# A change to a kernel

A Trainium2 kernel in raw Bass. Each change is traced through the code before it is run; then its result is given, and at the end why.

## The inputs

From the reference program:

~~~python
D_MODEL = 1024
BATCH = 1
SEQ = 256
DEPTH = 2
HGRN_HEADS = 8
HGRN_EXPAND = 128
HGRN_VDIM = 128
HGRN_KEY_WIDTH = HGRN_HEADS * HGRN_EXPAND
HGRN_VAL_WIDTH = HGRN_HEADS * HGRN_VDIM
HGRN_SCALE = HGRN_EXPAND ** -0.5
CHUNK = 64
F_MIN = 1e-6
CONV_CH = D_MODEL
CONV_K = 3
D_FF = 2816
N_EXPERTS = 8
TOP_K = 2
EPS = 1e-6
N_DENSE = (DEPTH + 1) // 2
N_MOE = DEPTH // 2
IN_SPLITS = (HGRN_KEY_WIDTH, HGRN_KEY_WIDTH, HGRN_VAL_WIDTH, HGRN_VAL_WIDTH,
             CONV_CH, CONV_CH, CONV_CH, D_MODEL, D_MODEL)
IN_WIDTH = sum(IN_SPLITS)
DEPTH_2 = 4
N_MIXERS = 3
N_HYENA = (DEPTH_2 + 2) // 3
N_ATTN = (DEPTH_2 + 1) // 3
N_POOL = DEPTH_2 // 3
HY_ORDER = 2
HY_SHORT = 3
HY_EMB = 33
HY_BANDS = (HY_EMB - 1) // 2
HY_FW = 64
HY_INNER = 2
HY_TARGET = 1e-2
HY_FAST_PCT = 0.3
HY_SLOW_PCT = 1.5
HY_MIN_DECAY = math.log(HY_TARGET) / HY_SLOW_PCT
HY_MAX_DECAY = math.log(HY_TARGET) / HY_FAST_PCT
HEAD_DIM = 64
N_HEADS = D_MODEL // HEAD_DIM
N_KV = N_HEADS // 4
WINDOW = 128
def setup_inputs(seed=0):
    out = dict(first_inputs(seed))
    for name, value in second_inputs(seed + 1).items():
        if name != "x":
            out[name + "_2"] = value
    return out
def setup_inputs(seed=0):
    import zlib
    import numpy as np
    out = dict(_drawn_inputs(seed))
    spreads = {}
    factors = {'lower_bounds': 3.55,
     'norm_mix_2': 2.992,
     'hy_b_in_2': 4.079,
     'hy_conv_b_2': 3.91,
     'hy_f_b1_2': 3.917,
     'hy_f_freq_2': 8.0,
     'at_q_gain_2': 8.0,
     'at_k_gain_2': 8.0,
     'at_sink_2': 8.0,
     'pl_b_2': 3.997,
     'pl_scale_2': 38.231,
     'norm_ffn_2': 4.029,
     'hy_b_out_2': 4.496,
     'rel_table_2': 3.459}
    for name, (base, spread) in spreads.items():
        noise = np.random.default_rng([zlib.crc32(name.encode()), seed]).standard_normal(out[name].shape)
        drawn = base * np.exp(spread * noise) if base else spread * noise
        out[name] = jnp.asarray(drawn.astype(out[name].dtype))
    for name, factor in factors.items():
        out[name] = (out[name] * factor).astype(out[name].dtype)
    return out
~~~

## The kernel

This version passes the check below. Parts that the changes do not touch are left out, as marked.

~~~python
import math
from contextlib import ExitStack, nullcontext
import numpy as np
import concourse.bass as bass
from concourse import mybir
F32 = mybir.dt.float32
F32R = mybir.dt.float32r
I32 = mybir.dt.int32
U8 = mybir.dt.uint8
ALU = mybir.AluOpType
ACT = mybir.ActivationFunctionType
AX = mybir.AxisListType
D = 1024
L = 256
T8 = 8
DFF = 2816
CAP = 128
# ... lines 18 to 20 left out
NSPLIT = 4
# ... lines 22 to 33 left out
    at, out = 0, {}
# ... lines 35 to 52 left out
        self.sem, self.when, self.bank_of, self.before = sem, {}, {}, {}
# ... lines 54 to 58 left out
        self.panels = dict.fromkeys(("pe", "act", "dve"), 0)
        self.fed = dict.fromkeys(("act", "dve"), 0)
    def up(self, name, *event):
        self.count[name] += 1
        if event:
            self.when[event] = (self.sem[name], self.count[name])
        return self.sem[name], 1
    def land(self, name, *event):
        self.count[name] += 16
        if event:
            self.when[event] = (self.sem[name], self.count[name])
        return self.sem[name], 16
    def note(self, name, *event):
        self.when[event] = (self.sem[name], self.count[name])
    def at(self, *event):
        assert event in self.when or self.counting, event
        return self.when.get(event) or (None, 0)
    def own(self, name):
        return self.sem[name], self.count[name]
# ... lines 78 to 82 left out
        self.before[group], self.owner[b] = self.owner[b], group
        self.bank_of[group] = b
        return b
    def release(self, *group):
        self.held.discard(self.bank_of[group])
# ... lines 88 to 91 left out
    reciprocal = memset = dma_start = wait_ge = copy_predicated = tensor_reduce = tensor_tensor_scan = op
# ... lines 93 to 101 left out
        self.X = sb("X", [128, T8, L])
        self.HX = sb("HX", [128, 2, T8, L], F32R)
# ... lines 104 to 108 left out
        self.ident = sb("ident", [128, 128])
# ... lines 110 to 113 left out
        self.epst = self.lbt[:, 34:35]
        self.small = sb("small", [128, 256])
        self.qkg = sb("qkg", [128, 2])
        self.hsb = sb("hsb", [128, L])
        self.work = sb("work", [128, WORK])
# ... lines 119 to 126 left out
        self.SELR = rounded("SELR", 8, [128, 2, 2, 128])
        self.HXB = rounded("HXB", 6, [128, 2, T8, L])
        self.rs = sb("rs", [128, L])
        self.rst = self.lbt[:, 32:34]
        self.over = sb("over", [128, 1], I32)
        self.psum = [ctx.enter_context(nc.psum_tensor(f"ps{i}", [128, 512], F32)) for i in range(8)]
        self.sq = self.buf8(11)
        self.wide_rs = self.rs[:, :].unsqueeze(1).to_broadcast([128, 2, L])
    def buf(self, i, n=1):
        return self.work[:, i * BUF:(i + n) * BUF]
    def buf8(self, i):
        return self.buf(i).rearrange("p (t n) -> p t n", t=T8)
    def col(self, name, i=0):
        c = COLS[name] + i
        return self.par[:, c:c + 1]
def kview(w, c0, c1, k0=0, k1=None):
# ... lines 143 to 158 left out
        for part in (1, 0, 2, 4, 6, 5, 7, 3, 8):
# ... lines 160 to 176 left out
    for part in (4, 0, 5, 1, 2, 3):
# ... lines 178 to 191 left out
        for off, kt, n, src in panels[i]:
# ... lines 193 to 214 left out
    hi = m.whi[:, i % NSPLIT, 0:n].bitcast(F32)
# ... lines 216 to 233 left out
def pe_take(e, k, m, *group):
    b = k.bank(*group)
    if k.before[group]:
        e.wait_ge(*k.at("free", *k.before[group]))
    return m.psum[b]
def pe_hold(e, k, m, *group):
    o = pe_take(e, k, m, *group)
    k.held.add(k.bank_of[group])
    return o
def ps(k, m, *group):
    return m.psum[k.bank_of.get(group, 0)]
# ... lines 245 to 255 left out
def pe_gemm(e, k, m, s, name, x, cols, fresh=None, after=None):
    for j in cols:
        i = pe_panel(e, k, m)
        w = weights(m, i, 8, 256)
        o = pe_take(e, k, m, "g", s, name, j)
        pe_weights_still(e, k, o[:, 0:L], w, 0, x, 0, 8, 0, fresh=fresh)
        fresh = None
        pe_weights_still(e, k, o[:, L:2 * L], w, 128, x, 0, 8, 0).then_inc(*k.up("mm", "g", s, name, j))
        k.note("mm", "used", i)
        if after:
            after(j)
# ... lines 267 to 278 left out
def act_rstd(e, k, m, s, rstd):
    e.wait_ge(*k.at("sums", s))
    o = ps(k, m, "sum", s)
    e.activation(rstd, o[:, 0:L], ACT.Ln, bias=m.epst[:, 0:1], scale=1.0 / D).then_inc(*k.up("act", "free", "sum", s))
    e.wait_ge(*k.own("act"))
    e.activation(rstd, rstd, ACT.Exp, scale=-0.5).then_inc(*k.up("act", "rstd", s))
def pe_last_sums(e, k, m, s, whole=True):
    o = pe_take(e, k, m, "sum", s)
    e.wait_ge(*k.at("sq sum", s))
    i = e.matmul(o[:, 0:L], m.ones[:, :], m.sq[:, 0, :], start=True, stop=whole)
    for c in () if whole else (6, 7):
        e.wait_ge(*k.at("sq", s, c))
        i = e.matmul(o[:, 0:L], m.ones[:, :], m.sq[:, c, :], start=False, stop=c == 7)
    i.then_inc(*k.up("mm", "sums", s))
# ... lines 293 to 304 left out
def dve_scale(e, k, m, s, c, h, rstd, gain):
    e.wait_ge(*k.at("rstd", s))
    e.wait_ge(*k.at("x", s, c))
    e.scalar_tensor_tensor(h[:, c, :], m.X[:, c, :], gain(c), rstd, ALU.mult, ALU.mult).then_inc(*k.up("dve", "h", s, c))
def low_part(e, k, m, s, c, h, engine):
    e.wait_ge(*k.at("hh", s, c))
    hi = m.HX[:, 0, c, :].bitcast(F32)
# ... lines 312 to 321 left out
def act_ahead(e, k, m, s, c0, n, nxt):
    if nxt:
        dst, gain = nxt
        for c in range(c0, c0 + n):
            e.wait_ge(*k.at("x", s, c))
            e.activation(dst[:, 0, c, :], m.X[:, c, :], ACT.Copy, scale=gain(c)).then_inc(*k.up("act", "xh", s, c))
    act_square(e, k, m, s, c0, n)
def dve_ahead(e, k, m, s, c0, n, nxt):
    if nxt:
        dst, gain = nxt
        for c in range(c0, c0 + n):
# ... lines 333 to 338 stand in the diff
    o = ps(k, m, "g", s, name, j)[:, :].rearrange("p (a n) -> p a n", a=2)
    e.tensor_tensor(dst.rearrange("p (a n) -> p a n", a=2), o, m.wide_rs, ALU.mult).then_inc(*k.up("dve", "free", "g", s, name, j))
def pool_times_norm(e, k, m, s, name, j, x, *event):
    e.wait_ge(*k.at("free", "g", s, name, j))
    v = x.rearrange("p (a n) -> p a n", a=2)
    e.tensor_tensor(v, v, m.wide_rs, ALU.mult).then_inc(*k.up("pool", *event))
def pe_factors_down(e, k, m, s, last):
    o = pe_take(e, k, m, "down", s)
    e.wait_ge(*k.at("rstd", last))
    e.wait_ge(*k.at("ident"))
    for j in range(2):
        i = e.transpose(o[:, j * 128:j * 128 + 128], m.rs[:, j * 128:j * 128 + 128], m.ident[:, :])
    i.then_inc(*k.up("mm", "down", s))
def act_factors_down(e, k, m, s):
    e.wait_ge(*k.at("down", s))
    o = ps(k, m, "down", s)[:, 0:256].rearrange("p (j n) -> p j n", j=2)
    e.activation(m.rst.unsqueeze(2), o[:, :, 0:1], ACT.Copy).then_inc(*k.up("act", "free", "down", s))
# ... lines 356 to 360 left out
    for c0 in (0, 4):
# ... lines 362 to 393 left out
    l0, l1 = lo[:, 0:8], lo[:, 8:16]
    mx, e0, e1, sm = (m.small[:, 8 * i:8 * i + 8] for i in range(4))
# ... lines 396 to 432 left out
        mm = pe_weights_still(e, k, o[:, L:2 * L], halves[h], 128, m.HX, 0, 4, 4 * h, first=h == 0, final=h == 1)
# ... lines 434 to 436 left out
def pe_hgrn(e, k, m, s, last, l):
# ... lines 438 to 474 left out
    S, G, V = m.buf(7), m.buf(0), m.buf(4)
# ... lines 476 to 487 left out
    def norm_o(j):
        if j == 0:
            for hp in range(4):
                o = pe_take(e, k, m, "on", s, hp)
                e.wait_ge(*k.at("osq", s, hp))
                e.matmul(o[:, :], m.ones[:, :], m.buf(6)[:, hp * 512:hp * 512 + 512], start=True, stop=True).then_inc(
# ... lines 494 to 500 stand in the diff
        e.wait_ge(*k.at("queries", s))
# ... lines 502 to 511 left out
def act_hgrn(e, k, m, panels, s, last, l, nxt):
# ... lines 513 to 538 left out
        e.activation(x, x, ACT.Sigmoid, scale=-1.0).then_inc(*k.up("act", "curve", s, "f", j))
# ... lines 540 to 602 left out
    for j in range(4):
        if j == 1:
# ... lines 605 to 609 left out
            for hp in range(4):
                pv = slice(hp * 512, hp * 512 + 512)
                e.wait_ge(*k.at("free", "on", s, hp))
                e.activation(m.buf(6)[:, pv], m.buf(6)[:, pv], ACT.Exp, scale=-0.5).then_inc(*k.up("act", "ors", s, hp))
        if j in (1, 2):
            for hp in (2 * j - 2, 2 * j - 1):
                e.wait_ge(*k.at("og", s, hp))
                for c in (2 * hp, 2 * hp + 1):
                    act_high(e, k, m, m.OX[:, 0, c, :], m.buf8(2)[:, c, :], "oh", s, c)
        act_panel(e, k, m, panels)
    for j in range(4):
        act_panel(e, k, m, panels)
        e.wait_ge(*k.at("merged", s, j))
        for c in (2 * j, 2 * j + 1):
# ... lines 624 to 629 stand in the diff
        e.wait_ge(*k.at("lb"))
        e.wait_ge(*k.at("curve", s, "f", j))
        for c in (2 * j, 2 * j + 1):
            om, lb = m.lbt[:, 16 + 8 * l + c:17 + 8 * l + c], m.lbt[:, 8 * l + c:8 * l + c + 1]
            e.tensor_scalar(m.buf8(0)[:, c, :], m.buf8(0)[:, c, :], om, lb, ALU.mult, ALU.add).then_inc(*k.up("dve"))
            e.tensor_scalar(m.buf8(2)[:, c, :], m.buf8(2)[:, c, :], om, None, ALU.mult).then_inc(*k.up("dve"))
# ... lines 636 to 716 left out
    for j in range(4):
        ga, gb = m.buf(10)[:, j * 512:j * 512 + 512], m.buf(1)[:, j * 512:j * 512 + 512]
        e.wait_ge(*k.at("g", s, "proj", j))
        e.tensor_tensor(ga, ga, ps(k, m, "g", s, "proj", j)[:, :], ALU.mult).then_inc(*k.up("dve", "free", "g", s, "proj", j))
        e.wait_ge(*k.own("dve"))
        e.tensor_tensor(ga, ga, gb, ALU.add).then_inc(*k.up("dve", "merged", s, j))
        for c in (2 * j, 2 * j + 1):
            e.wait_ge(*k.at("mh", s, c))
            dve_low(e, k, m, m.HX[:, 1, c, :], m.buf8(10)[:, c, :], m.HX[:, 0, c, :], "mx", s, c)
        dve_panel(e, k, m, panels)
    dve_out(e, k, m, panels, s, nxt)
def dve_out(e, k, m, panels, s, nxt):
# ... lines 729 to 734 stand in the diff
def dve_conv(e, k, m, s, l, cs):
    vp = conv_rows(m)
    for c in cs:
        o, cc = m.buf8(5)[:, c, :], m.buf8(6)[:, c, :]
        w1, w2 = (m.col("conv_w", (l * 3 + j) * 8 + c) for j in (1, 2))
        e.wait_ge(*k.at("tap", s, c))
        e.scalar_tensor_tensor(o, vp[:, c, 1:L + 1], w1, o, ALU.mult, ALU.add).then_inc(*k.up("dve"))
        e.wait_ge(*k.own("dve"))
        e.scalar_tensor_tensor(o, vp[:, c, 2:L + 2], w2, o, ALU.mult, ALU.add).then_inc(*k.up("dve"))
        e.wait_ge(*k.own("dve"))
        e.wait_ge(*k.at("normed", s, "c", 3))
        e.tensor_tensor(cc, cc, o, ALU.mult).then_inc(*k.up("dve", "conv", s, c))
# ... lines 747 to 754 left out
    n, lo, up, (pv, gv, qv, kv) = level_views(m, i)
# ... lines 756 to 789 left out
def pe_ffn(e, k, m, s, last, after=None):
# ... lines 791 to 815 left out
def act_ffn(e, k, m, panels, s, last, nxt, after=None, sums=True):
# ... lines 817 to 825 left out
        hi = m.HID[:, 0, 2 * j:2 * j + 2, :]
# ... lines 827 to 830 left out
        for part in range(3):
# ... lines 832 to 840 left out
def dve_ffn(e, k, m, panels, s, last, nxt, after=None):
# ... lines 842 to 853 left out
        hi = m.HID[:, 0, 2 * j:2 * j + 2, :]
# ... lines 855 to 858 left out
        for part in range(3):
# ... lines 860 to 882 left out
        src = ((a["hy_f_b1_2"][f], 0), (a["hy_f_bi_2"][f, 0], 1), (a["hy_f_bi_2"][f, 1], 2), (a["hy_f_freq_2"][f], 3))
# ... lines 884 to 896 left out
def dve_feature(e, k, m, st):
# ... lines 898 to 909 left out
    for c in (C1, C2, C3):
        e.wait_ge(*k.own("dve"))
        e.scalar_tensor_tensor(u, n, -c, u, ALU.mult, ALU.add).then_inc(*k.up("dve"))
# ... lines 913 to 918 left out
def moe_views(m):
    sc = m.buf(9)[:, 1280:1536]
    names = ("lg", "io", "oh1", "oh2", "cand", "tmp", "gates", "msk", "rk")
    v = {n: sc[:, 16 * i:16 * i + 16].rearrange("p (j e) -> p j e", j=2) for i, n in enumerate(names)}
    for i, n in enumerate(("m1", "m2", "i1", "ex", "w1", "w2")):
# ... lines 924 to 929 stand in the diff
    v["Y"] = m.buf(10).rearrange("p (e n) -> p e n", e=2)
    v["sil"] = m.buf(11)[:, 0:1024].rearrange("p (a n) -> p a n", a=2)
    v["hf"] = m.buf(11)[:, 1024:2048].rearrange("p (a n) -> p a n", a=2)
    v["TX"] = [m.HX[:, p].rearrange("p t n -> p (t n)").rearrange("p (j n) -> p j n", j=2) for p in range(2)]
    return v
def twice(x):
    return x.to_broadcast([128, 2, 8])
# ... lines 937 to 959 stand in the diff
    e.matmul(o[:, 8:16], m.ones[:, :], ms[:, 0:8], start=False, stop=True)
    e.matmul(o[:, 16:24], m.ones[:, :], ms[:, 0:8], start=True, stop=False)
    e.matmul(o[:, 16:24], m.ones[:, :], ms[:, 8:16], start=False, stop=True).then_inc(*k.up("mm", "rank", s))
    pe_gather(e, k, m, v, s, 0)
    for x in range(8):
# ... lines 965 to 981 left out
        for j in range(11):
            n = pe_panel(e, k, m)
            wh, wl = weights(m, n, 2, 1024)
            for kk in range(2):
# ... lines 986 to 988 left out
                for c in range(2):
                    cs = slice(c * 512, c * 512 + 512)
# ... lines 991 to 1026 left out
def pe_gather(e, k, m, v, s, p):
    for t in range(8):
        o = pe_take(e, k, m, "ga", s, p, t)
        if t == 0:
            e.wait_ge(*k.at("places", s, p))
            e.wait_ge(*k.at("tx", s))
        for part in range(2):
            for j in range(2):
                i = e.matmul(o[:, part * L:(part + 1) * L], v["TX"][part][:, j, t * 128:t * 128 + 128],
# ... lines 1036 to 1041 stand in the diff
    mm.then_inc(*k.up("mm", "sgt", s, p))
def pe_scatter(e, k, m, v, s, p):
    e.wait_ge(*k.at("y", s, 2 * p + 1))
    e.wait_ge(*k.at("free", "sgt", s, p))
    for c2 in range(4):
        o = pe_take(e, k, m, "back", s, p, c2)
        for c in range(2):
            ch = 2 * c2 + c
            for i in range(2):
# ... lines 1051 to 1068 stand in the diff
    for x in range(8):
        p, i = divmod(x, 2)
        if x == 6:
            act_hyena_loads(e, k, m, a, 0, ("ga", s, 3, 7), ("gt free", s, 2))
# ... lines 1073 to 1099 left out
def act_turn_hidden(e, k, m, s, x, j):
# ... lines 1101 to 1104 left out
    src = ps(k, m, "tr", s, x, j)[:, 0:n].rearrange("p (a n) -> p a n", n=128)
    act_high(e, k, m, m.HT[0][:, 4 * j:4 * j + n // 128, :], src, "hidh", s, x, j)
def act_gather(e, k, m, v, s, p):
    G = m.GT[p % 2]
    for t in range(8):
        e.wait_ge(*k.at("ga", s, p, t))
        if p >= 2 and t == 0:
            e.wait_ge(*k.at("gt free", s, p - 2))
        e.activation(G[:, t, :, :], ps(k, m, "ga", s, p, t)[:, :].rearrange("p (a n) -> p a n", a=2), ACT.Copy).then_inc(
            *k.up("act", "free", "ga", s, p, t))
    k.note("act", "gt", s, p)
    e.wait_ge(*k.at("sgt", s, p))
    if p >= 2:
# ... lines 1118 to 1138 stand in the diff
        e.tensor_reduce(top, v["lg"], AX.X, ALU.max).then_inc(*k.up("dve"))
        e.wait_ge(*k.own("dve"))
        e.tensor_tensor(v["cand"], v["lg"], twice(top), ALU.is_equal).then_inc(*k.up("dve"))
# ... lines 1142 to 1144 left out
        e.tensor_reduce(v["i1"], v["cand"], AX.X, ALU.min).then_inc(*k.up("dve"))
        e.wait_ge(*k.own("dve"))
        e.tensor_tensor(oh, v["io"], twice(v["i1"]), ALU.is_equal).then_inc(*k.up("dve"))
    first_max(v["m1"], v["oh1"])
# ... lines 1149 to 1151 left out
    e.tensor_tensor(v["lg"], v["lg"], v["tmp"], ALU.add).then_inc(*k.up("dve"))
# ... lines 1153 to 1159 stand in the diff
    e.reciprocal(v["w1"], v["w1"]).then_inc(*k.up("dve"))
    e.wait_ge(*k.own("dve"))
    e.tensor_tensor(v["w2"], v["w1"], v["ex"], ALU.mult).then_inc(*k.up("dve"))
    e.wait_ge(*k.own("dve"))
    e.tensor_tensor(v["oh1"], v["oh1"], twice(v["w1"]), ALU.mult).then_inc(*k.up("dve"))
# ... lines 1165 to 1181 stand in the diff
            n = hidden_width(j)
# ... lines 1183 to 1195 left out
            if j == 1 and i == 0 and p > 0:
# ... lines 1197 to 1202 stand in the diff
                dve_turn_hidden(e, k, m, s, x, 5)
    dve_scatter(e, k, m, s, 3)
def dve_turn_hidden(e, k, m, s, x, j):
    e.wait_ge(*k.at("hidh", s, x, j))
    n = hidden_width(j)
    src = ps(k, m, "tr", s, x, j)[:, 0:n].rearrange("p (a n) -> p a n", n=128)
    hi = m.HT[0][:, 4 * j:4 * j + n // 128, :]
    dve_low(e, k, m, m.HT[1][:, 4 * j:4 * j + n // 128, :], src, hi, "free", "tr", s, x, j)
# ... lines 1211 to 1223 stand in the diff
        e.wait_ge(*k.at("back", s, p, c2))
        e.tensor_tensor(x, x, ps(k, m, "back", s, p, c2)[:, :].rearrange("p (a n) -> p a n", a=2), ALU.add).then_inc(
# ... lines 1226 to 1234 stand in the diff
def crowded_weights(m, half, kt):
    return m.buf(5 + half)[:, 0:kt * 256].rearrange("p (k n) -> p k n", k=kt)
def sp_crowded(e, k, m, a):
    for x in range(8):
        panels = a["c_experts"][x]
        for j in range(11):
            for half in range(2):
# ... lines 1242 to 1244 left out
                if j < 10:
                    for k4 in range(2):
                        src = panels[4 * (j // 2) + 2 * half + k4].rearrange("p (k n) -> p k n", k=4)
# ... lines 1248 to 1252 left out
        for j in range(4):
            for n, (k0, k1) in enumerate(((0, 8), (8, 16), (16, 22))):
# ... lines 1255 to 1260 left out
                for k2 in range(k0 // 2, k1 // 2):
                    src = panels[22 + k2].rearrange("p (k n) -> p k n", k=2)
                    e.dma_start(crowded_weights(m, 0, k1 - k0)[:, 2 * k2 - k0:2 * k2 - k0 + 2, :],
                                src[:, :, 256 * j:256 * j + 256]).then_inc(*k.land("o_w1", "o y in", x, j, n))
def pe_crowded(e, k, m):
    gb, hid, so, part = crowded_views(m)
    gates = moe_views(m)["gates"]
    H = m.buf8(7)
    e.wait_ge(*k.at("o gates"))
    for p in range(4):
        for i in range(2):
            for j in range(2):
                ge = gates[:, j, 2 * p + i:2 * p + i + 1].to_broadcast([128, 128])
# ... lines 1274 to 1305 left out
    gb, hid, so, part = crowded_views(m)
# ... lines 1307 to 1315 left out
def dve_crowded(e, k, m):
    gb, hid, so, part = crowded_views(m)
    v = moe_views(m)
    e.tensor_scalar(v["msk"], v["rk"], float(CAP) - 0.5, None, ALU.is_gt).then_inc(*k.up("o_dve"))
    e.wait_ge(*k.own("o_dve"))
    e.tensor_tensor(v["gates"], v["gates"], v["msk"], ALU.mult).then_inc(*k.up("o_dve", "o gates"))
    for x in range(8):
# ... lines 1323 to 1328 left out
        for j in range(4):
            e.wait_ge(*k.at("o y", x, j, 2))
            for c in range(2):
# ... lines 1332 to 1334 left out
                X = m.X[:, 2 * j + c, :]
# ... lines 1336 to 1344 left out
FW, BW, EVEN, ODD, KR, KI = (1, 9), (2, 10), (6, 11), (5, 4), (7, 2), (8, 1)
DECAY = (4, 8)
# ... lines 1347 to 1357 left out
def scale_columns(m, o_):
    return m.lbt[:, 36 + 8 * o_:44 + 8 * o_]
def act_hyena_loads(e, k, m, a, f, *free):
# ... lines 1361 to 1363 left out
    e.dma_start(m.buf(DECAY[f]).rearrange("p (j n) -> p j n", j=2), a["c_decay"]).then_inc(*k.land("hy_in", "hy_in", f))
def act_dft_load(e, k, m, a, s):
    e.dma_start(dft_view(m), a["c_dft"]).then_inc(*k.land("misc_in", "dft", s))
def pe_filters(e, k, m, s, f, o_):
    hs, hb, fw3 = filter_rows(m, f)
    e.wait_ge(*k.at("hy_in", f))
    e.wait_ge(*k.at("sin", 2))
    for d, x in ((0, hs), (1, hb)):
        if d:
            e.wait_ge(*k.at("backward", s))
        for j in range(2):
# ... lines 1375 to 1381 stand in the diff
    e.wait_ge(*k.at("dft", s))
    for o_ in range(2):
# ... lines 1384 to 1393 stand in the diff
            mm = e.matmul(o[:, ch:ch + 1], m.buf(FW[o_])[:, ch * 128:ch * 128 + 128], m.ones[:, 0:1], start=True, stop=True)
        mm.then_inc(*k.up("mm", "l1", s, o_))
def pe_turn_z(e, k, m, s, o_, c):
    z = m.buf8(6)
# ... lines 1398 to 1400 left out
        e.wait_ge(*k.at("z", s, 0, 2 * c + 1))
# ... lines 1402 to 1408 stand in the diff
    e.wait_ge(*k.at("free", "zt", s, o_, 1, c))
    for fr in range(2):
        for part in range(2):
            o = pe_take(e, k, m, "zf", s, o_, fr, c, part)
            for j in range(2):
                mm = e.matmul(o[:, :], dft[:, part, j, fr * 128:fr * 128 + 128],
                              m.buf(0)[:, j * 1024 + c * 512:j * 1024 + c * 512 + 512], start=j == 0, stop=j == 1)
            mm.then_inc(*k.up("mm", "zf", s, o_, fr, c, part))
def pe_back(e, k, m, s, o_, c):
    dft = dft_view(m)
    Y = (m.buf(9), m.buf(10))
    e.wait_ge(*k.at("Y part", s, o_, 2 * c + 1, 1))
    for c2 in (2 * c, 2 * c + 1):
        o = pe_take(e, k, m, "zi", s, o_, c2)
        for i in range(2):
            ch = 2 * c2 + i
            for n4 in range(4):
                fr, part = divmod(n4, 2)
# ... lines 1427 to 1429 left out
def pe_hyena(e, k, m, s, last):
# ... lines 1431 to 1444 left out
    pe_gemm(e, k, m, s, "out", m.HX, range(4), fresh=("zx", s))
def act_absolute(e, k, m, s, o_):
# ... lines 1447 to 1475 stand in the diff
        if o_ == 0:
# ... lines 1477 to 1479 left out
        e.activation(m.buf(0)[:, j * 1024 + c * 512:j * 1024 + c * 512 + 512], ps(k, m, "zt", s, o_, j, c)[:, :],
                     ACT.Copy).then_inc(*k.up("act", "free", "zt", s, o_, j, c))
def act_bias_z(e, k, m, s, f, o_, c):
    z = m.buf8(6)
    e.wait_ge(*k.at("zt", s, o_, 1, c))
    for ch in range(4 * c, 4 * c + 4):
        e.activation(z[:, ch, :], z[:, ch, :], ACT.Copy, scale=m.col("hy_f_bias_2", 16 * f + 8 * o_ + ch)).then_inc(
            *k.up("act", "zb", s, o_, ch))
def act_hyena(e, k, m, a, panels, s, last, f, nxt):
# ... lines 1489 to 1500 left out
    for j in range(12):
# ... lines 1502 to 1511 left out
        for i in range(2):
            c = 2 * j + i
            e.activation(m.buf8(4 + c // 8)[:, c % 8, :], pp[c][:, 0:L], ACT.Identity, bias=m.col("hy_conv_b_2", 24 * f + c),
                         scale=m.col("hy_conv_w_2", 72 * f + c)).then_inc(*k.up("act", "tap", s, c))
# ... lines 1516 to 1529 left out
    dec = m.buf(DECAY[f]).rearrange("p (j n) -> p j n", j=2)
# ... lines 1531 to 1541 left out
    for dst, op, name in ((even, ALU.add, "even"), (odd, ALU.subtract, "odd")):
# ... lines 1543 to 1551 left out
def dve_spectrum(e, k, m, s, o_, c):
    for fr in range(2):
# ... lines 1554 to 1556 left out
        yr, yi, m0, m1 = products(m, n, sl)
# ... lines 1558 to 1573 left out
def dve_back(e, k, m, s, o_, c):
    z, gate, rn = m.buf8(6), m.buf8(4 + o_), scale_columns(m, o_)
    for c2 in (2 * c, 2 * c + 1):
        e.wait_ge(*k.at("zi", s, o_, c2))
        o = ps(k, m, "zi", s, o_, c2)
        for i in range(2):
            ch = 2 * c2 + i
            e.wait_ge(*k.at("zb", s, o_, ch))
            e.scalar_tensor_tensor(z[:, ch, :], o[:, i * L:(i + 1) * L], rn[:, ch:ch + 1], z[:, ch, :], ALU.mult, ALU.add).then_inc(
                *k.up("dve"))
        k.note("dve", "free", "zi", s, o_, c2)
# ... lines 1585 to 1601 stand in the diff
        for i in range(2):
            c = 2 * j + i
            o = m.buf8(4 + c // 8)[:, c % 8, :]
            w = [m.col("hy_conv_w_2", (f * 3 + t) * 24 + c) for t in range(3)]
            e.wait_ge(*k.at("tap", s, c))
            e.scalar_tensor_tensor(o, pp[c][:, 1:L + 1], w[1], o, ALU.mult, ALU.add).then_inc(*k.up("dve"))
            e.wait_ge(*k.own("dve"))
            e.scalar_tensor_tensor(o, pp[c][:, 2:L + 2], w[2], o, ALU.mult, ALU.add).then_inc(*k.up("dve", "cv", s, c))
    for o_ in range(2):
# ... lines 1611 to 1636 left out
    for o_ in range(2):
# ... lines 1638 to 1649 left out
    for o_ in range(2):
# ... lines 1651 to 1769 left out
    mx, neg, den, es = attn_small(m)
# ... lines 1771 to 1782 left out
        e.activation(f, f, ACT.Exp, scale=-0.5).then_inc(*k.up("act", "hrs", s, n))
# ... lines 1784 to 1843 left out
    mx, neg, den, es = attn_small(m)
# ... lines 1845 to 2018 left out
    for c0, c1 in ((0, 4), (4, 6), (6, 7), (7, 8)):
# ... lines 2020 to 2033 left out
def pool_program(e, k, m, a):
# ... lines 2035 to 2038 left out
    pool_sums(e, k, m, "hgrn0")
# ... lines 2040 to 2047 stand in the diff
    pool_hyena(e, k, m, "hy0", "final")
# ... lines 2049 to 2065 left out
def act_program(e, k, m, a, panels):
    act_begin(e, k, m, a, panels)
    act_hgrn(e, k, m, panels, "hgrn0", "x", 0, before_ffn(m, "norm_ffn", 0))
    def features(j):
        if j in FEATURE_TURNS:
            act_feature(e, k, m, FEATURE_TURNS[j])
    def loads(j):
# ... lines 2073 to 2078 stand in the diff
    crowded(e, k, m, act_crowded)
    k.note("o_act", "o end", "o_act")
    act_dft_load(e, k, m, a, "hy0")
    for c in range(4):
        act_square(e, k, m, "moe", 2 * c, 2)
    act_final(e, k, m, "final", "moe")
# ... lines 2085 to 2095 left out
def dve_program(e, k, m, panels):
    dve_begin(e, k, m, panels)
    dve_hgrn(e, k, m, panels, "hgrn0", "x", 0, before_ffn(m, "norm_ffn", 0))
    def features(j):
        if j in FEATURE_TURNS:
# ... lines 2101 to 2107 stand in the diff
    crowded(e, k, m, dve_crowded)
    k.note("o_dve", "o end", "o_dve")
    dve_filters(e, k, m, "hy0", 0, 0)
    dve_final(e, k, m, "final", "moe")
# ... lines 2112 to 2156 left out
        panels = panel_list(a)
# ... lines 2158 to 2198 left out
def constants():
# ... lines 2200 to 2209 left out
    masks = np.zeros((128, 8, 128), np.uint8)
# ... lines 2211 to 2213 left out
    c["c_masks"] = masks
# ... lines 2215 to 2229 stand in the diff
    c["c_z"] = np.ascontiguousarray(z.T)
    t, u = np.arange(L)[None, :], np.arange(L)[:, None]
    windows = np.zeros((L, 4, L), f)
    for i, w in enumerate((2, 4, 8, 16)):
        lo, hi = np.clip(t - w // 2, 0, L), np.clip(t + w // 2 + 1, 0, L)
# ... lines 2235 to 2265 left out
~~~

## The check

Each version is built for the chip and then run in the instruction-level simulator with its race detector on. The run must end, and the outputs must be finite and agree with the reference within bounds. A version can fail by a data race, a semaphore race, a deadlock, NaN or inf, wrong values, a read of memory that it has not written, or a refusal by the build. The simulator fills memory that was never written with NaN and refuses most reads of bytes that still belong to an earlier tile.

## Change 1, to the kernel above

~~~diff
--- before.py
+++ after.py
@@ -333,6 +333,8 @@
             e.wait_ge(*k.at("xh", s, c))
             e.scalar_tensor_tensor(dst[:, 1, c, :], m.X[:, c, :], gain(c), dst[:, 0, c, :].bitcast(F32), ALU.mult, ALU.subtract).then_inc(
                 *k.up("dve", "hx", s, c))
+def routed_rows(m, c):
+    return m.buf8(7)[:, c, :], m.X[:, c, :], m.col("norm_ffn", 8 + c)
 def dve_times_norm(e, k, m, s, last, name, j, dst):
     e.wait_ge(*k.at("g", s, name, j))
     e.wait_ge(*k.at("rstd", last))
@@ -494,7 +496,17 @@
                     *k.up("mm", "on", s, hp))
     pe_gemm(e, k, m, s, "conv", m.CX, range(4), fresh=("cx", s), after=norm_o)
     pe_gemm(e, k, m, s, "proj", m.OX, range(4), fresh=("ox", s))
-    pe_gemm(e, k, m, s, "out", m.HX, range(4), fresh=("mx", s))
+    if l == 1:
+        pe_hold(e, k, m, "route", s)
+    pe_gemm(e, k, m, s, "out", m.HX, range(4), fresh=("mx", s), after=lambda j: pe_route(e, k, m, s, 2 * j - 2) if l and j else None)
+def pe_route(e, k, m, s, c0):
+    o = ps(k, m, "route", s)
+    e.wait_ge(*k.at("router"))
+    for c in (c0, c0 + 1):
+        e.wait_ge(*k.at("xg", s, c))
+        i = e.matmul(o[0:8, 0:L], moe_views(m)["rw"][:, c, :], routed_rows(m, c)[0], start=c == 0, stop=c == 7)
+    if c0 == 6:
+        i.then_inc(*k.up("mm", "route", s))
 def pe_scores(e, k, m, s, i):
     if i == 0:
         e.wait_ge(*k.at("keys", s))
@@ -624,6 +636,10 @@
             act_high(e, k, m, m.HX[:, 0, c, :], m.buf8(10)[:, c, :], "mh", s, c)
     for j in range(4):
         act_panel(e, k, m, panels)
+        if l == 1:
+            dst, x, gain = routed_rows(m, 2 * j)
+            e.wait_ge(*k.at("x", s, 2 * j))
+            e.activation(dst, x, ACT.Copy, scale=gain).then_inc(*k.up("act", "xg", s, 2 * j))
         act_ahead(e, k, m, s, 2 * j, 2, nxt)
 def dve_hgrn(e, k, m, panels, s, last, l, nxt):
     def keys(j):
@@ -729,6 +745,10 @@
     for j in range(4):
         dve_panel(e, k, m, panels)
         dve_add_x(e, k, m, s, "out", j)
+        if s == "hgrn1":
+            dst, x, gain = routed_rows(m, 2 * j + 1)
+            e.wait_ge(*k.at("x", s, 2 * j + 1))
+            e.tensor_scalar(dst, x, gain, None, ALU.mult).then_inc(*k.up("dve", "xg", s, 2 * j + 1))
         if j:
             dve_ahead(e, k, m, s, 2 * j - 2, 2, nxt)
     dve_ahead(e, k, m, s, 6, 2, nxt)
@@ -924,6 +944,7 @@
         v[n] = sc[:, 240 + 2 * i:242 + 2 * i].rearrange("p (j o) -> p j o", o=1)
     v["masks"] = sc[:, 112:128]
     v["rw"] = m.small[:, 128:192].rearrange("p (k e) -> p k e", k=8)
+    v["across"] = m.buf(9)[0:8, 0:L]
     v["iota"], v["upper"] = m.buf(9)[:, 1024:1152], m.buf(9)[:, 1152:1280]
     v["SG"] = m.buf(8)[:, 1536:2048].rearrange("p (j e n) -> p j e n", j=2, e=2)
     v["SGT"] = [m.buf(8)[:, 512 + 512 * i:1024 + 512 * i].rearrange("p (e n) -> p e n", e=2) for i in range(2)]
@@ -937,23 +958,26 @@
 def pe_moe(e, k, m, s, last):
     v = moe_views(m)
     H = m.buf8(7)
-    pe_last_sums(e, k, m, last, False)
-    o = pe_take(e, k, m, "route", s)
-    e.wait_ge(*k.at("moe consts"))
-    for j in range(2):
-        for t in range(8):
-            e.wait_ge(*k.at("h", last, t))
-            i = e.matmul(o[:, 8 * j:8 * j + 8], H[:, t, j * 128:j * 128 + 128], v["rw"][:, t, :], start=t == 0, stop=t == 7)
-    i.then_inc(*k.up("mm", "route", s))
+    pe_route(e, k, m, last, 6)
+    k.release("route", last)
     e.wait_ge(*k.at("ident"))
-    for j in range(2):
-        for c4 in range(2):
+    for c4 in range(2):
+        for j in range(2):
             o = pe_take(e, k, m, "ht", s, j, c4)
             for c in range(4):
+                e.wait_ge(*k.at("xg", last, 4 * c4 + c))
                 i = e.transpose(o[:, c * 128:c * 128 + 128], H[:, 4 * c4 + c, j * 128:j * 128 + 128], m.ident[:, :])
             i.then_inc(*k.up("mm", "ht", s, j, c4))
+    pe_last_sums(e, k, m, last, False)
+    o = pe_take(e, k, m, "logits", s)
+    e.wait_ge(*k.at("logits across", s))
+    for j in range(2):
+        i = e.transpose(o[:, 8 * j:8 * j + 8], v["across"][:, j * 128:j * 128 + 128], m.ident[0:8, 0:8])
+    i.then_inc(*k.up("mm", "logits", s))
+    pe_factors_down(e, k, m, s, last)
     o = pe_take(e, k, m, "rank", s)
     ms, upper = v["masks"], v["upper"]
+    e.wait_ge(*k.at("moe consts"))
     e.wait_ge(*k.at("msk", s))
     e.matmul(o[:, 0:8], upper, ms[:, 0:8], start=True, stop=True)
     e.matmul(o[:, 8:16], upper, ms[:, 8:16], start=True, stop=False)
@@ -1036,6 +1060,7 @@
                              m.SELR[:, j, :, :].rearrange("p e n -> p (e n)"), start=j == 0, stop=j == 1)
         i.then_inc(*k.up("mm", "ga", s, p, t))
     o = pe_take(e, k, m, "sgt", s, p)
+    e.wait_ge(*k.at("gated", s, p))
     for i in range(2):
         for j in range(2):
             mm = e.transpose(o[:, i * L + j * 128:i * L + j * 128 + 128], v["SG"][:, j, i, :], m.ident[:, :])
@@ -1051,18 +1076,23 @@
                 mm = e.matmul(o[:, c * L:(c + 1) * L], v["Y"][:, i, ch * 128:ch * 128 + 128], v["SGT"][p % 2][:, i, :],
                               start=i == 0, stop=i == 1)
         mm.then_inc(*k.up("mm", "back", s, p, c2))
+def act_router_in(e, k, m, a):
+    w = a["router_w"][0].rearrange("(k p) e -> p k e", p=128)
+    e.dma_start(moe_views(m)["rw"], w).then_inc(*k.land("misc_in", "router"))
 def act_moe(e, k, m, a, panels, s, last):
     v = moe_views(m)
     e.wait_ge(*k.at("x", last, 0))
-    e.dma_start(v["rw"], a["router_w"][0].rearrange("(k p) e -> p k e", p=128)).then_inc(*k.land("misc_in"))
     e.dma_start(v["iota"], a["c_iota"][0, :].partition_broadcast(128)).then_inc(*k.land("misc_in"))
     e.dma_start(v["upper"], a["c_upper"]).then_inc(*k.land("misc_in", "moe consts"))
-    act_rstd(e, k, m, last, m.buf(9)[:, 0:L])
-    for j in range(2):
-        for c4 in range(2):
+    e.activation(m.small[:, 192:193], m.epst[:, 0:1], ACT.Ln).then_inc(*k.up("act"))
+    act_rstd(e, k, m, last, m.rs[:, :])
+    act_factors_down(e, k, m, s)
+    e.wait_ge(*k.own("act"))
+    for c4 in range(2):
+        for j in range(2):
             e.wait_ge(*k.at("ht", s, j, c4))
             hi = v["TX"][0][:, j, c4 * 512:c4 * 512 + 512]
-            e.activation(hi, ps(k, m, "ht", s, j, c4)[:, :], ACT.Copy).then_inc(*k.up("act", "txh", s, j, c4))
+            e.activation(hi, ps(k, m, "ht", s, j, c4)[:, :], ACT.Copy, scale=m.rst[:, j:j + 1]).then_inc(*k.up("act", "txh", s, j, c4))
     e.wait_ge(*k.at("ex", s))
     e.activation(v["ex"], v["ex"], ACT.Exp).then_inc(*k.up("act", "exp", s))
     act_gather(e, k, m, v, s, 0)
@@ -1118,21 +1148,13 @@
         e.wait_ge(*k.at("back", s, p - 2, 3))
     e.activation(v["SGT"][p % 2], ps(k, m, "sgt", s, p)[:, :].rearrange("p (e n) -> p e n", e=2), ACT.Copy).then_inc(
         *k.up("act", "free", "sgt", s, p))
-def dve_moe(e, k, m, panels, s, last, gain):
+def dve_moe(e, k, m, panels, s, last):
     v = moe_views(m)
-    H = m.buf8(7)
-    for c in range(T8):
-        dve_scale(e, k, m, last, c, H, m.buf(9)[:, 0:L], gain)
-    for j in range(2):
-        for c4 in range(2):
-            e.wait_ge(*k.at("txh", s, j, c4))
-            cs = slice(c4 * 512, c4 * 512 + 512)
-            hi = v["TX"][0][:, j, cs].bitcast(F32)
-            e.tensor_tensor(v["TX"][1][:, j, cs], ps(k, m, "ht", s, j, c4)[:, :], hi, ALU.subtract).then_inc(
-                *k.up("dve", "free", "ht", s, j, c4))
-    k.note("dve", "tx", s)
-    e.wait_ge(*k.at("route", s))
-    e.tensor_copy(v["lg"], ps(k, m, "route", s)[:, 0:16].rearrange("p (j e) -> p j e", j=2)).then_inc(*k.up("dve", "free", "route", s))
+    e.wait_ge(*k.at("route", last))
+    e.tensor_copy(v["across"], ps(k, m, "route", last)[0:8, 0:L]).then_inc(*k.up("dve", "free", "route", last))
+    k.note("dve", "logits across", s)
+    e.wait_ge(*k.at("logits", s))
+    e.tensor_copy(v["lg"], ps(k, m, "logits", s)[:, 0:16].rearrange("p (j e) -> p j e", j=2)).then_inc(*k.up("dve", "free", "logits", s))
     e.wait_ge(*k.at("numbers", s))
     def first_max(top, oh):
         e.wait_ge(*k.own("dve"))
@@ -1153,7 +1175,27 @@
     first_max(v["m2"], v["oh2"])
     e.wait_ge(*k.own("dve"))
     e.tensor_tensor(v["msk"], v["oh1"], v["oh2"], ALU.add).then_inc(*k.up("dve", "msk", s))
-    e.tensor_tensor(v["ex"], v["m2"], v["m1"], ALU.subtract).then_inc(*k.up("dve", "ex", s))
+    e.tensor_tensor(v["ex"], v["m2"], v["m1"], ALU.subtract).then_inc(*k.up("dve"))
+    e.wait_ge(*k.at("msk", s))
+    e.tensor_scalar(v["rk"], v["msk"], -1000.0, 1000.0, ALU.mult, ALU.add).then_inc(*k.up("dve"))
+    e.wait_ge(*k.at("rank", s))
+    e.wait_ge(*k.own("dve"))
+    o = ps(k, m, "rank", s)
+    e.tensor_tensor(v["rk"], v["rk"], o[:, 0:16].rearrange("p (j e) -> p j e", j=2), ALU.add).then_inc(*k.up("dve"))
+    e.tensor_reduce(v["i1"][:, 0, :], o[:, 16:24], AX.X, ALU.max).then_inc(*k.up("dve", "free", "rank", s))
+    dve_places(e, k, m, v, s, 0)
+    e.tensor_scalar(v["i1"][:, 1, :], v["i1"][:, 0, :], float(CAP), None, ALU.is_gt).then_inc(*k.up("dve"))
+    e.wait_ge(*k.own("dve"))
+    e.tensor_copy(m.over[:, :], v["i1"][:, 1, :]).then_inc(*k.up("dve", "over"))
+    for c4 in range(2):
+        for j in range(2):
+            e.wait_ge(*k.at("txh", s, j, c4))
+            cs = slice(c4 * 512, c4 * 512 + 512)
+            hi = v["TX"][0][:, j, cs].bitcast(F32)
+            e.scalar_tensor_tensor(v["TX"][1][:, j, cs], ps(k, m, "ht", s, j, c4)[:, :], m.rst[:, j:j + 1], hi, ALU.mult, ALU.subtract).then_inc(
+                *k.up("dve", "free", "ht", s, j, c4))
+    k.note("dve", "tx", s)
+    e.tensor_tensor(v["ex"], v["ex"], m.rst.unsqueeze(2), ALU.mult).then_inc(*k.up("dve", "ex", s))
     e.wait_ge(*k.at("exp", s))
     e.tensor_scalar(v["w1"], v["ex"], 1.0, None, ALU.add).then_inc(*k.up("dve"))
     e.wait_ge(*k.own("dve"))
@@ -1165,17 +1207,7 @@
     e.tensor_tensor(v["oh2"], v["oh2"], twice(v["w2"]), ALU.mult).then_inc(*k.up("dve"))
     e.wait_ge(*k.own("dve"))
     e.tensor_tensor(v["gates"], v["oh1"], v["oh2"], ALU.add).then_inc(*k.up("dve"))
-    e.tensor_scalar(v["rk"], v["msk"], -1000.0, 1000.0, ALU.mult, ALU.add).then_inc(*k.up("dve"))
-    e.wait_ge(*k.at("rank", s))
-    e.wait_ge(*k.own("dve"))
-    o = ps(k, m, "rank", s)
-    e.tensor_tensor(v["rk"], v["rk"], o[:, 0:16].rearrange("p (j e) -> p j e", j=2), ALU.add).then_inc(*k.up("dve"))
-    e.tensor_reduce(v["i1"][:, 0, :], o[:, 16:24], AX.X, ALU.max).then_inc(*k.up("dve", "free", "rank", s))
-    e.wait_ge(*k.own("dve"))
-    e.tensor_scalar(v["i1"][:, 1, :], v["i1"][:, 0, :], float(CAP), None, ALU.is_gt).then_inc(*k.up("dve"))
-    e.wait_ge(*k.own("dve"))
-    e.tensor_copy(m.over[:, :], v["i1"][:, 1, :]).then_inc(*k.up("dve", "over"))
-    dve_places(e, k, m, v, s, 0)
+    dve_gated(e, k, m, v, s, 0)
     for x in range(8):
         p, i = divmod(x, 2)
         for j in range(6):
@@ -1197,6 +1229,7 @@
                 dve_scatter(e, k, m, s, p - 1)
             if j == 1 and i == 1 and p < 3:
                 dve_places(e, k, m, v, s, p + 1)
+                dve_gated(e, k, m, v, s, p + 1)
         for j in range(11):
             dve_panel(e, k, m, panels)
             if j == 0:
@@ -1211,13 +1244,20 @@
     k.note("dve", "hid", s, x, j)
 def dve_places(e, k, m, v, s, p):
     if p:
+        e.wait_ge(*k.at("ga", s, p - 1, 7))
+    e.wait_ge(*k.own("dve"))
+    for i in range(2):
+        for j in range(2):
+            rc = v["rk"][:, j, 2 * p + i:2 * p + i + 1]
+            e.tensor_scalar(m.SELR[:, j, i, :], v["iota"], rc, None, ALU.is_equal).then_inc(*k.up("dve", "places", s, p))
+def dve_gated(e, k, m, v, s, p):
+    if p:
         e.wait_ge(*k.at("sgt", s, p - 1))
     e.wait_ge(*k.own("dve"))
     for i in range(2):
         for j in range(2):
             rc, ge = (v[n][:, j, 2 * p + i:2 * p + i + 1] for n in ("rk", "gates"))
-            e.tensor_scalar(m.SELR[:, j, i, :], v["iota"], rc, None, ALU.is_equal).then_inc(*k.up("dve"))
-            e.tensor_scalar(v["SG"][:, j, i, :], v["iota"], rc, ge, ALU.is_equal, ALU.mult).then_inc(*k.up("dve", "places", s, p))
+            e.tensor_scalar(v["SG"][:, j, i, :], v["iota"], rc, ge, ALU.is_equal, ALU.mult).then_inc(*k.up("dve", "gated", s, p))
 def dve_scatter(e, k, m, s, p):
     for c2 in range(4):
         x = m.X[:, 2 * c2:2 * c2 + 2, :]
@@ -1226,9 +1266,15 @@
             *k.up("dve", "free", "back", s, p, c2))
 def pool_numbers(e, k, m, s, last):
     io = moe_views(m)["io"]
-    e.wait_ge(*k.at("rstd", last))
+    e.wait_ge(*k.at("x", last, 0))
     for x in range(8):
         e.memset(io[:, :, x:x + 1], float(x - 16)).then_inc(*k.up("pool", "numbers", s))
+def pool_rows(e, k, m, s, last):
+    e.wait_ge(*k.at("ht", s, 1, 1))
+    e.wait_ge(*k.at("rstd", last))
+    for j in range(4):
+        x = m.buf(7)[:, j * 512:j * 512 + 512].rearrange("p (a n) -> p a n", a=2)
+        e.tensor_tensor(x, x, m.wide_rs, ALU.mult).then_inc(*k.up("pool"))
 def crowded_views(m):
     hid = m.buf(0, 3)[:, 0:22 * L].rearrange("p (t n) -> p t n", n=L)
     return m.buf8(3), hid, m.buf(9)[:, 0:512], m.buf(8)[:, 0:L]
@@ -1375,7 +1421,7 @@
             for c in range(2):
                 o = pe_take(e, k, m, "fil", s, o_, d, j, c)
                 cc = d * 2048 + o_ * 1024 + c * 512
-                e.matmul(o[:, :], x[:, j:L:2], fw3[:, cc:cc + 512], start=True, stop=True).then_inc(
+                e.matmul(o[:, :], x[:, j * 128:j * 128 + 128], fw3[:, cc:cc + 512], start=True, stop=True).then_inc(
                     *k.up("mm", "fil", s, o_, d, j, c))
 def pe_spectra(e, k, m, s, last):
     dft = dft_view(m)
@@ -1384,10 +1430,12 @@
         for part, src in ((0, m.buf(EVEN[o_])), (1, m.buf(ODD[o_]))):
             for c in range(2):
                 e.wait_ge(*k.at("odd" if part else "even", s, o_, c))
-                for j in range(2):
-                    o = pe_take(e, k, m, "spec", s, o_, part, c, j)
-                    e.matmul(o[:, :], dft[:, part, j, 0:128], src[:, j * 1024 + c * 512:j * 1024 + c * 512 + 512],
-                             start=True, stop=True).then_inc(*k.up("mm", "spec", s, o_, part, c, j))
+                for fr in range(2):
+                    o = pe_take(e, k, m, "spec", s, o_, part, fr, c)
+                    for j in range(2):
+                        mm = e.matmul(o[:, :], dft[:, part, j, fr * 128:fr * 128 + 128],
+                                      src[:, j * 1024 + c * 512:j * 1024 + c * 512 + 512], start=j == 0, stop=j == 1)
+                    mm.then_inc(*k.up("mm", "spec", s, o_, part, fr, c))
         o = pe_take(e, k, m, "l1", s, o_)
         e.wait_ge(*k.at("abs", s, o_))
         for ch in range(8):
@@ -1402,7 +1450,7 @@
     for j in range(2):
         o = pe_take(e, k, m, "zt", s, o_, j, c)
         for i in range(4):
-            mm = e.transpose(o[:, i * 128:i * 128 + 128], z[:, 4 * c + i, j:L:2], m.ident[:, :])
+            mm = e.transpose(o[:, i * 128:i * 128 + 128], z[:, 4 * c + i, j * 128:j * 128 + 128], m.ident[:, :])
         mm.then_inc(*k.up("mm", "zt", s, o_, j, c))
 def pe_forward(e, k, m, s, o_, c):
     dft = dft_view(m)
@@ -1447,29 +1495,15 @@
     for b in (FW[o_], BW[o_]):
         e.wait_ge(*k.at("odd", s, o_, 1))
         e.activation(m.buf(b), m.buf(b), ACT.Abs).then_inc(*k.up("act", "absolute", s, b))
-def spectrum_parts(m, o_, part, c):
-    x = m.buf((KI if part else KR)[o_])
-    return x[:, c * 512:c * 512 + 512], x[:, 1024 + c * 512:1536 + c * 512]
 def act_spectrum(e, k, m, s, o_, part):
+    dst = m.buf((KI if part else KR)[o_])
     if o_:
         e.wait_ge(*k.at("l1", s, 0))
     for c in range(2):
-        lower, upper = spectrum_parts(m, o_, part, c)
-        e.wait_ge(*k.at("spec", s, o_, part, c, 1))
-        e.activation(upper, ps(k, m, "spec", s, o_, part, c, 1)[:, :], ACT.Copy).then_inc(*k.up("act", "free", "spec", s, o_, part, c, 1))
-def dve_spectra(e, k, m, s, o_):
-    for part in range(2):
-        for c in range(2):
-            lower, upper = spectrum_parts(m, o_, part, c)
-            e.wait_ge(*k.at("spec", s, o_, part, c, 0))
-            e.wait_ge(*k.at("free", "spec", s, o_, part, c, 1))
-            o = ps(k, m, "spec", s, o_, part, c, 0)[:, :]
-            e.tensor_tensor(lower, o, upper, ALU.add).then_inc(*k.up("dve"))
-            e.wait_ge(*k.own("dve"))
-            if part:
-                e.tensor_tensor(upper, upper, o, ALU.subtract).then_inc(*k.up("dve", "free", "spec", s, o_, part, c, 0))
-            else:
-                e.tensor_tensor(upper, o, upper, ALU.subtract).then_inc(*k.up("dve", "free", "spec", s, o_, part, c, 0))
+        for fr in range(2):
+            e.wait_ge(*k.at("spec", s, o_, part, fr, c))
+            e.activation(dst[:, fr * 1024 + c * 512:fr * 1024 + c * 512 + 512], ps(k, m, "spec", s, o_, part, fr, c)[:, :], ACT.Copy).then_inc(
+                *k.up("act", "free", "spec", s, o_, part, fr, c))
 def act_turn_z(e, k, m, s, f, o_, c):
     for j in range(2):
         e.wait_ge(*k.at("zt", s, o_, j, c))
@@ -1585,17 +1619,13 @@
         e.wait_ge(*k.own("dve"))
         zz = z[:, 2 * c2:2 * c2 + 2, :]
         e.tensor_tensor(zz, zz, gate[:, 2 * c2:2 * c2 + 2, :], ALU.mult).then_inc(*k.up("dve", "z", s, o_, c2))
-def dve_factors_l1(e, k, m, s, o_):
-    e.wait_ge(*k.at("l1", s, o_))
-    e.reciprocal(scale_columns(m, o_), ps(k, m, "l1", s, o_)[:, 0:8]).then_inc(*k.up("dve", "free", "l1", s, o_))
 def dve_hyena(e, k, m, panels, s, last, f, gain, nxt):
     dve_halves(e, k, m, s, last, 0)
     dve_halves(e, k, m, s, last, 1)
-    dve_spectra(e, k, m, s, 0)
     dve_norm_alone(e, k, m, last, m.buf8(0), m.rs[:, :], gain)
-    dve_factors_l1(e, k, m, s, 0)
-    dve_spectra(e, k, m, s, 1)
-    dve_factors_l1(e, k, m, s, 1)
+    for o_ in range(2):
+        e.wait_ge(*k.at("l1", s, o_))
+        e.reciprocal(scale_columns(m, o_), ps(k, m, "l1", s, o_)[:, 0:8]).then_inc(*k.up("dve", "free", "l1", s, o_))
     pp = pads(m)
     for j in range(12):
         dve_panel(e, k, m, panels)
@@ -2040,8 +2070,9 @@
     pool_ffn(e, k, m, "ffn0")
     pool_sums(e, k, m, "ffn0")
     pool_hgrn(e, k, m, "hgrn1")
+    pool_numbers(e, k, m, "moe", "hgrn1")
     pool_sums(e, k, m, "hgrn1", False)
-    pool_numbers(e, k, m, "moe", "hgrn1")
+    pool_rows(e, k, m, "moe", "hgrn1")
     k.note("pool", "places filled", "pool")
     crowded(e, k, m, lambda *args: None)
     pool_backward(e, k, m, "hy0")
@@ -2073,6 +2104,7 @@
         if j == 2:
             act_hyena_loads(e, k, m, a, 1)
     act_ffn(e, k, m, panels, "ffn0", "hgrn0", before_mixer(m, "norm_mix", 1), after=features)
+    act_router_in(e, k, m, a)
     act_hgrn(e, k, m, panels, "hgrn1", "ffn0", 1, None)
     act_moe(e, k, m, a, panels, "moe", "hgrn1")
     k.note("act", "places filled", "act")
@@ -2101,7 +2133,7 @@
             dve_feature(e, k, m, FEATURE_TURNS[j])
     dve_ffn(e, k, m, panels, "ffn0", "hgrn0", before_mixer(m, "norm_mix", 1), after=features)
     dve_hgrn(e, k, m, panels, "hgrn1", "ffn0", 1, None)
-    dve_moe(e, k, m, panels, "moe", "hgrn1", lambda c: m.col("norm_ffn", 8 + c))
+    dve_moe(e, k, m, panels, "moe", "hgrn1")
     for c in range(T8):
         k.note("dve", "x", "moe", c)
     k.note("dve", "places filled", "dve")
@@ -2215,15 +2247,13 @@
     n, k = np.arange(256)[:, None], np.arange(256)[None, :]
     ph = ((2 * k + 1) * n) % 1024 * (2 * np.pi / 1024)
     fc, fs = np.cos(ph), -np.sin(ph)
-    places = np.concatenate([np.arange(0, 256, 2), np.arange(1, 256, 2)])
-    turned = np.concatenate([np.arange(128), np.arange(255, 127, -1)])
-    m = np.stack([fc[places][:, turned], fs[places][:, turned], fc.T[turned] / 256, fs.T[turned] / 256])
+    m = np.stack([fc, fs, fc.T / 256, fs.T / 256])
     c["c_dft"] = np.ascontiguousarray(m.reshape(4, 2, 128, 256).transpose(2, 0, 1, 3).astype(f))
     pos = np.linspace(0.0, 1.0, L, dtype=f)[:, None]
     lo, hi = math.log(1e-2) / 1.5, math.log(1e-2) / 0.3
     deltas = np.abs(np.linspace(lo, hi, D, dtype=f))
     dec = np.exp(-pos * deltas[None, :]).astype(f)
-    c["c_decay"] = np.ascontiguousarray(dec[places].reshape(2, 128, D).transpose(1, 0, 2))
+    c["c_decay"] = np.ascontiguousarray(dec.reshape(2, 128, D).transpose(1, 0, 2))
     fr = np.linspace(1e-4, 15, 16, dtype=f)[None, :]
     ang = (f(2.0 * math.pi / L) * np.arange(L, dtype=f)[:, None]) * fr
     z = np.concatenate([pos, np.cos(ang), -np.sin(ang)], axis=1).astype(f)
~~~

### Trace

1. Hunks in order.
- `routed_rows` names `buf8(7)[:, c, :]`, `X` and the gain column.
- `pe_hgrn` holds bank "route" for l == 1, and `pe_route` runs two of eight router matmuls per trip.
- ACT writes even rows of `buf8(7)` and DVE odd rows, event "xg".
- `across` = `buf(9)[0:8, 0:256]`.
- `pe_moe`: route finish, `ht` transposes, sums, "logits" transposes, factors down, rank.
- "gated" is split from "places".
- The router DMA moves earlier, on `misc_in`.
- `act_moe` writes `m.rs` and `m.rst`, and scales `ht`.
- `dve_moe` is reordered.
- `pool_numbers` moves; `pool_rows` scales `buf(7)`.
- The hyena DFT goes from folded halves to natural order, `dve_spectra` is removed, and the constants follow.

2. Route loop. `after` fires at j = 1, 2, 3 with c0 = 0, 2, 4, and `pe_moe` adds c0 = 6, so start falls at c = 0 and stop at c = 7. Can PE wait on a row that needs a later PE instruction? Trip j = 1 waits for xg 0 and 1, which need x from `out` group 0, issued before it. At c0 = 4 rows 4 and 5 need group 2, also issued. The last call needs group 3. No cycle.

3. Is the accumulating bank safe? `pe_hold` adds it to `held`, so other `first_mm` matmuls go to other banks; `k.release` comes only after the stop. A later owner waits for `"free", "route", last`, which DVE raises when it copies to `across`. Shapes: stationary [128, 8], moving [128, 256], output [8, 256] fp32, 1 KiB in one bank. Closed.

4. Writing `buf8(7)` early: does `S = m.buf(7)` in HGRN still have readers? Row 0 waits for x 0, hence for `out` group 0, whose contraction takes all eight `HX` rows. Every merge is behind it, and PE's earlier reads precede it: the Trainium skill's TensorE page states that matmuls complete in program order. The printed reads are covered; the body of the scores is not printed.

5. The router semaphore. `misc_in` is shared, and the DMA page warns that two DMAs in flight on one semaphore can satisfy a wait early. Can the iota load help the "router" wait? `act_moe` issues iota only after `act_hgrn` has waited for x 6, from `out` group 3. PE passed the "router" wait in trip j = 1, before group 3. So the router landed first. Iota and upper are waited for together, at the final count "moe consts". `small[:, 128:192]` is filled before HGRN 1; the printed users of `small` take columns 0 to 31, and others are left out.

6. `ht` order: c4 = 0 with j = 0, 1, then c4 = 1. Each transpose waits for its own xg, so the last group "ht", 1, 1 covers all reads of raw rows, and the route matmuls precede them. `pool_rows` waits for that and for rstd, then scales four disjoint 512-column blocks in place in SBUF, a legal GpSimd operand. Reading `m.rs` follows the Exp.

Who later overwrites `buf(7)`? `act_spectrum` with KR[0] = 7. Its chain passes through PE's wait on "backward" from `pool_backward`, a later Pool increment than `pool_rows`. Ordered.

7. Who else reads `m.rs` when ACT overwrites it? Its old readers in HGRN 1 feed the merged rows and so x; "sums" needs the squares of those rows. The DVE and Pool reads therefore precede. `pe_factors_down` waits for rstd and ident, ACT copies columns 0 and 128 to `rst`, waits on its own counter, then uses it as scale. DVE reads `rst` after txh, a later ACT count. Covered.

8. Deadlock in the MoE start. PE: route, ht, sums, logits (waits for across), down (rstd), rank (msk), gather (places, tx), sgt (gated). DVE: across, logits, numbers, msk, rank, places, over, txh, ex, exp, gates, gated. ACT: rstd, down, txh, ex, exp, gather. Each wait points to something already issued upstream. Banks: four ht, sum, logits, down and rank make eight; the gather that reuses an ht bank waits for "free ht", which DVE raises after rank and ACT's txh, neither depending on the gather. No cycle.

9. DVE hazards. `rk` waits for msk. The sum waits on own. `dve_places` waits on own before reading `rk`, which also covers `i1[:, 0]`. Iota is ordered through PE's "moe consts" wait and then "rank". `ex` times `rst` has shapes [128, 2, 1] on both sides, and `ex` was covered by several own waits. `gates` is covered by the own wait in `dve_gated`.

For p = 1, SELR waits for "ga", 0, 7 and SG for "sgt", 0, their respective last readers. "sgt" waits for "gated". Closed.

10. Values. Per-token rstd is positive, so top-two selection on unscaled logits is unchanged, and the softmax difference is scaled by `rst` before Exp. TX is ht·rst, with the low part ht·rst − hi. `H` is normalised in place before the crowded path. The masking constant that excludes the first maximum is left out; the verdict does not rest on it.

11. `pool_numbers` now waits for x 0 only and writes `io` in `buf(9)`. By step 4 that follows every merge, so printed HGRN contents are spent. `across` uses columns 0:256, `io` lies beyond 1280: disjoint.

12. Hyena. Filters, z transposes, decay and forward DFT rows are all in natural time order; the inverse table is in natural frequency order. `act_spectrum` puts fr at `fr * 1024 + c * 512`, where the old lower and upper halves stood. PE makes part, c, fr, and ACT drains c, fr within a part: matching order.

With `dve_spectra` gone, DVE's spectrum now reads data written by ACT; where is the wait? Lines 1554 to 1556 are left out, but DVE must read "zf", which PE makes after "free zt" from ACT, an increment in `act_turn_z`. If the spectra precede that on ACT's FIFO queue, as the missing body of `act_hyena` must show, the order follows. KR[1] = 2 and KI[1] = 1 overlay BW[0] and FW[0]; the wait for l1 0 remains.

l1 banks: DVE frees l1 0 after `dve_norm_alone`, as before, and nothing in that norm needs the second spectrum. No cycle appears.

13. Weighing: no fault found on printed lines. The riskiest new access is DVE's read of KR and KI written by ACT, closed by the "zf" wait through "free zt". Next is the early in-place reuse of `buf(7)`, closed by x 0 and "ht", 1, 1. Forecast: the version should pass.

Verdict before the run: it passes the check (chance of passing: 77 in 100).

### Result

The version passed the check. It also gave the right result on a Trainium2 chip.

## Why change 1 passed

A near version failed with a data race:

~~~text
RaceCondition: Single-core race (core 0)
READ(work) without proper synchronization with prior op WRITE(work) which is DVE instruction #590, but this READ is only synchronized with DVE instructions through #589.
Prior Instruction I-7975 : DVE TensorTensor wait:S[s_dve]>=589 out=[dt.float32@work_set+19824:[[24592, 128], [1, 16]]] in=[dt.float32@work_set+19744:[[24592, 128], [1, 16]], dt.float32@work_set+19760:[[24592, 128], [1, 16]]] op=AluOpType.add  update:S[s_dve]++1
[cut]
~~~

From that version to this one:

~~~diff
--- before.py
+++ after.py
@@ -1177,4 +1177,5 @@
     e.tensor_tensor(v["msk"], v["oh1"], v["oh2"], ALU.add).then_inc(*k.up("dve", "msk", s))
     e.tensor_tensor(v["ex"], v["m2"], v["m1"], ALU.subtract).then_inc(*k.up("dve"))
+    e.wait_ge(*k.at("msk", s))
     e.tensor_scalar(v["rk"], v["msk"], -1000.0, 1000.0, ALU.mult, ALU.add).then_inc(*k.up("dve"))
     e.wait_ge(*k.at("rank", s))
~~~

The easiest place to break was the early computation of `rk`. `msk` is written by an add that raises "msk". The next DVE instruction forms `ex` from `m2` and `m1`, and then `rk` is made from `msk`. The line `e.wait_ge(*k.at("msk", s))` makes DVE wait for the add's own increment before that read.

The near version lacks only this line. Its message names the writer: `TensorTensor` add, output `work_set+19824`, inputs 19744 and 19760. Taking 2048 columns per buffer, `buf(9)` column 1280 is 19712, and offsets 112, 32 and 48 are `msk`, `oh1` and `oh2`. The add waited for `s_dve` at 589 and is itself #590. A READ ordered only through #589 can overlap it. The reading instruction is cut from the message; it is likely the `tensor_scalar` for `rk`.

The rule comes from the message and the Trainium skill's VectorE page: program order alone does not make a same-engine read after write safe. That page also measured that one intervening DVE op removed the stale read, and `ex` stands between, so harm from the near version on a chip is unclear; not run.

Before the change, `rk` stood after `gates`, behind several `e.wait_ge(*k.own("dve"))` lines that covered `msk`.

The trace in hindsight. The forecast was right. Step 9 decided it: "`rk` waits for msk" closes exactly the hazard that the near version shows, though the last step ranked the `KR`/`KI` read and the reuse of `buf(7)` as riskier.

Step 5 is false in "the printed users of `small` take columns 0 to 31": the added `e.activation(m.small[:, 192:193], ...)` also uses it, at column 192, just outside the router's 128 to 191.

Steps 4, 5, 10 and 12 rested partly on left-out lines: the scores body, other users of `small`, the masking constant and the body of `act_hyena`. The pass settles these doubts for the simulator, and the separate chip run gave the right result.

To carry over. When a block of Vector instructions is moved earlier past semaphore waits, check for each operand that a wait or an explicit drain that covers its writer, directly or through another engine, still stands between write and read, even when both are on the same engine.
